# A change to a kernel

A Trainium2 kernel in Tile. Each change is traced through the code before it is run; then its result is given, and at the end why.

## The inputs

From the reference program:

~~~python
D_MODEL = 1024
BATCH = 1
SEQ = 256
DEPTH = 2
CHUNK = 64
HEAD_DIM = 64
N_MIX_HEADS = D_MODEL // HEAD_DIM
MEM_HEADS = 4
SELF_HEADS = N_MIX_HEADS - MEM_HEADS
SWA_KV_HEADS = 3
SWA_GROUP = SELF_HEADS // SWA_KV_HEADS
WINDOW = 128
WINDOW_CHUNKS = WINDOW // CHUNK
ROT_DIM = HEAD_DIM // 4
ROT_HALF = ROT_DIM // 2
ROPE_THETA = 500000.0
FOX_BLOCK = 128
MEM_LEN = 256
D_FF = ((8 * D_MODEL // 3 + 127) // 128) * 128
N_EXPERTS = 8
TOP_K = 2
EXPERT_BLOCK = 128
LN_EPS = 1e-5
NEG = -1e30
ATTN_SCALE = HEAD_DIM ** -0.5
DN_ALPHA = (2.0 * DEPTH) ** 0.25
DN_BETA = (8.0 * DEPTH) ** -0.25
N_SWA_LAYERS = (DEPTH + 1) // 2
N_FOX_LAYERS = DEPTH // 2
SWA_IN = (SELF_HEADS + 2 * SWA_KV_HEADS + MEM_HEADS) * HEAD_DIM
FOX_IN = (3 * SELF_HEADS + MEM_HEADS) * HEAD_DIM + SELF_HEADS
N_META = 16
ROPE_THETA_2 = 10000.0
EPS = 1e-6
A_HEADS = 4
A_DK = 128
A_DV = 128
A_CONV = 4
B_HEADS = 4
B_DH = 128
IDX_HEADS = 8
IDX_DIM = 64
TOPK_MAX = 256
TOPK_DIV = 4
Q_BLOCK = 64
def setup_inputs(seed=0):
    out = dict(first_inputs(seed))
    for name, value in second_inputs(seed + 1).items():
        if name != "x":
            out[name + "_2"] = value
    return out
def setup_inputs(seed=0):
    import zlib
    import numpy as np
    out = dict(_drawn_inputs(seed))
    spreads = {}
    factors = {'attn_sinks': 8.0,
     'a_out_norm_2': 5.472,
     'q_norm_2': 8.0,
     'k_norm_2': 8.0,
     'kidx_norm_2': 4.041,
     'norm_ffn_2': 2.687}
    for name, (base, spread) in spreads.items():
        noise = np.random.default_rng([zlib.crc32(name.encode()), seed]).standard_normal(out[name].shape)
        drawn = base * np.exp(spread * noise) if base else spread * noise
        out[name] = __import__('jax').numpy.asarray(drawn.astype(out[name].dtype))
    for name, factor in factors.items():
        out[name] = (out[name] * factor).astype(out[name].dtype)
    return out
~~~

## The kernel

This version passes the check below. Parts that the changes do not touch are left out, as marked.

~~~python
import math
from contextlib import ExitStack
import numpy as np
import concourse.bass as bass
import concourse.tile as tile
from concourse import mybir
from concourse.bass import ds
F = mybir.dt.float32
R = mybir.dt.float32r
BF = mybir.dt.bfloat16
I32 = mybir.dt.int32
U32 = mybir.dt.uint32
AF = mybir.ActivationFunctionType
OP = mybir.AluOpType
AX = mybir.AxisListType
D = 1024
KB = 8
S = 256
NM = 16
T2 = S + NM
DFF = 2816
FB = DFF // 128
# ... lines 23 to 29 left out
def make_consts():
    p = np.arange(128)
    cols = {}
    cols["ident"] = np.eye(128)
# ... lines 34 to 49 left out
    cols["iota"] = np.tile(p[None, :], (128, 1)) * 1.0
# ... lines 51 to 82 left out
    while b < 128:
        same = (p[:, None] // (2 * b)) == (p[None, :] // (2 * b))
        m = same * ((p[:, None] // b) % 2 == 0) * ((p[None, :] // b) % 2 == 1) * 1.0
        lev.append(m[:, (p // b) % 2 == 1] if b > 1 else -m.T)
# ... lines 87 to 89 left out
    for k, v in cols.items():
        off[k] = (n, v.shape[1])
        n += v.shape[1]
        parts.append(v.astype(np.float32))
    return np.concatenate(parts, 1), off
class Kern:
    def __init__(self, ctx, tc, ins, out, cst, coff, dbg=None, stop=None):
        self.ctx, self.tc, self.nc, self.i, self.out = ctx, tc, tc.nc, ins, out
        self.dbg = dbg or (lambda *a: None)
        self.stop = stop
        ep = ctx.enter_context
        self.cp = ep(tc.tile_pool(name="cst", bufs=1))
        self.ap_ = ep(tc.tile_pool(name="act", bufs=1))
        self.cst_d, self.coff = cst, coff
        self.n_w = self.n_r = 0
# ... lines 105 to 111 stand in the diff
        return self.ps.tile([128, 512], F, tag="pt", name="pt", bufs=self.nps[1])
    def sc(self):
        return self.ps.tile([128, 512], F, tag="sc", name="sc", bufs=self.nps[2])
    def raw(self):
        if self.spare:
            self.n_r += 1
            if self.n_r % 7 > 4:
                return self.idle("xl")
        return self.wp.tile([128, 2048], F, tag="raw", name="raw", bufs=self.nwb[0])
    def ax(self):
        return self.ps.tile([128, 512], F, tag="ax", name="ax", bufs=1)
    def idle(self, tag):
        return self.ap_.tile([128, KB * T2], F, tag=tag, name="raw" + tag, bufs=2 if tag != "xa" else 1)[:, :2048]
    def x_a(self):
        return self.ap_.tile([128, KB, T2], F, tag="xa", name="xa", bufs=1)
    def x_b(self):
        return self.mp.tile([128, KB, S], F, tag="xb", name="xb", bufs=1)
    def pair(self, T=T2):
        h = self.ap_.tile([128, KB, T2], R, tag="xh", name="xh", bufs=2)
        l = self.ap_.tile([128, KB, T2], R, tag="xl", name="xl", bufs=2)
        return h[:, :, :T], l[:, :, :T]
    def split(self, h, l, src, scale=None):
        nc = self.nc
        nc.scalar.activation(h, src, AF.Copy)
        nc.vector.tensor_tensor(l, src, h.bitcast(F), op=OP.subtract)
    def fetch(self, src, kb, c, raw=None):
        raw = self.raw() if raw is None else raw
        self.nc.sync.dma_start(raw[:, :kb * c].rearrange("p (k c) -> p k c", k=kb), src)
        return raw
    def load_w(self, src, kb, c):
        nc = self.nc
        raw = self.ahead.pop(0) if self.ahead else None
        h = self.wp.tile([128, 2048], R, tag="wh", name="wh", bufs=self.nwb[1])
        l = self.wp.tile([128, 2048], R, tag="wl", name="wl", bufs=self.nwb[1])
        n = kb * c
        if raw is None:
            raw = self.fetch(src, kb, c)
# ... lines 149 to 160 stand in the diff
        per = max(1, 2048 // c)
        g = []
        k = 0
        while k < nk:
            n = min(per, nk - k)
            g.append((k, n))
            k += n
        return g
    def linear(self, xs, w, c0, c, blocks, T, evac, tokmajor=(), accs=None, raws=None):
        nc = self.nc
        xh, xl = xs
        nk = xh.shape[1]
        wv = w.rearrange("(k p) c -> p k c", p=128)
        gs = self.kgroups(nk, c)
        fb = []
        for b in blocks:
            if isinstance(b, tuple):
                o, m = b
                fb.append((m, (lambda o, m: (lambda a: a[:, ds(o, m)]))(o, m)))
            else:
                fb.append((128, b))
        units = [("f", i) for i in range(len(fb))]
        for i, (o, m, ev) in enumerate(tokmajor):
            units += [("t", i, tt) for tt in range((T + 127) // 128)]
        ps = {u: self.acc() for u in units} if len(gs) > 1 else {}
        for k0, n in gs:
            wh, wl = self.load_w(wv[:, k0:k0 + n, ds(c0, c)], n, c)
            for u in units:
                if len(gs) == 1:
                    ps[u] = self.acc()
                for j in range(n):
                    k = k0 + j
                    st, sp = k == 0, k == nk - 1
                    if u[0] == "f":
                        m, f = fb[u[1]]
                        o = ps[u][:m, :T]
                        nc.tensor.matmul(o, f(wh[:, j]), xh[:, k], start=st, stop=False)
                        nc.tensor.matmul(o, f(wh[:, j]), xl[:, k], start=False, stop=False)
                        nc.tensor.matmul(o, f(wl[:, j]), xh[:, k], start=False, stop=sp)
                    else:
# ... lines 201 to 204 left out
                        nc.tensor.matmul(o, xh[:, k, ds(t0, tn)], wh[:, j, ds(off, m)], start=st, stop=False)
                        nc.tensor.matmul(o, xl[:, k, ds(t0, tn)], wh[:, j, ds(off, m)], start=False, stop=False)
                        nc.tensor.matmul(o, xh[:, k, ds(t0, tn)], wl[:, j, ds(off, m)], start=False, stop=sp)
# ... lines 208 to 212 left out
    def consts(self):
# ... lines 214 to 219 left out
        self.ident = self.c["ident"]
# ... lines 221 to 224 left out
    def vectors(self):
        nc = self.nc
        self.identb = self.cp.tile([128, 128], BF, name="identb")
        nc.vector.tensor_copy(self.identb, self.ident)
        self.causb = self.cp.tile([128, 128], BF, name="causb")
        nc.vector.tensor_copy(self.causb, self.c["causal"])
        I = self.i
# ... lines 232 to 234 left out
        r = self.ap_.tile([128, T2], F, tag="sq", name="rows", bufs=2)[:, :128]
        o = 0
        vt = self.cp.tile([128, 128], F, name="vec1")
        for name, m in rows1:
            nc.scalar.dma_start(r[o:o + m, :], I[name].rearrange("l (k p) -> (l k) p", p=128))
            self.v[name] = vt[:, o:o + m].rearrange("p (l k) -> p l k", l=2)
            o += m
        p = self.pt()
        nc.tensor.transpose(p[:, :128], r, self.ident)
# ... lines 244 to 247 left out
        r = self.ap_.tile([128, T2], F, tag="sq", name="rows", bufs=2)[:, :128]
        nc.vector.memset(r, 0.0)
        nc.scalar.dma_start(r[:96], I["conv_a_2"].rearrange("l i (k p) -> (l i k) p", p=128))
        for i, name in enumerate(("a_out_norm_2", "q_norm_2", "k_norm_2")):
            nc.scalar.dma_start(r[96 + 2 * i:98 + 2 * i], I[name])
        nc.scalar.dma_start(r[102:104, :64], I["kidx_norm_2"])
        vt = self.cp.tile([128, 128], F, name="vec2")
        p = self.pt()
        nc.tensor.transpose(p[:, :128], r, self.ident)
# ... lines 257 to 259 left out
        for i, name in enumerate(("a_out_norm_2", "q_norm_2", "k_norm_2", "kidx_norm_2")):
            self.vn[name] = vt[:, 96 + 2 * i:98 + 2 * i]
        vt = self.cp.tile([128, 2, 66], F, name="vec3")
        for l in range(2):
            r = self.ap_.tile([128, T2], F, tag="sq", name="rows", bufs=2)[:, :128]
            nc.scalar.dma_start(r[:66], I["conv_ffn_2"][l].rearrange("i (k p) -> (i k) p", p=128))
            p = self.pt()
            nc.tensor.transpose(p[:, :66], r[:66], self.ident[:66, :66])
            nc.vector.tensor_copy(vt[:, l], p[:, :66])
            self.convf.append(vt[:, l].rearrange("p (i k) -> p i k", i=3))
        self.sinks = self.cp.tile([128, 12], F, name="sinks")
        nc.scalar.dma_start(self.sinks, I["attn_sinks"].to_broadcast([128, 12]))
        self.brout = self.cp.tile([128, 8], F, name="brout")
        nc.scalar.dma_start(self.brout, I["b_router"].to_broadcast([128, 8]))
        self.bforg = self.cp.tile([12, 1], F, name="bforg")
        nc.scalar.dma_start(self.bforg, I["b_forget"].rearrange("o h -> h o"))
    def load_T(self, pool, src, name):
        nc = self.nc
        raw = self.raw()
        for t in range(2):
            nc.sync.dma_start(raw[:, ds(t * D, D)], src[ds(t * 128, 128), :])
        return [raw[:, :D], raw[:, D:]]
    def turn(self, toks, xT, xh, xl):
        nc = self.nc
        for t, a in enumerate(toks):
            for g in range(2):
                p = self.pt()
                for b in range(4):
                    nc.tensor.transpose(p[:, ds(b * 128, 128)], a[:, ds((g * 4 + b) * 128, 128)], self.ident)
                pv = p.rearrange("p (b t) -> p b t", b=4)
                o = (slice(None), slice(g * 4, g * 4 + 4), ds(t * 128, 128))
                if xT is not None:
                    nc.vector.tensor_copy(xT[o], pv)
                nc.scalar.activation(xh[o], pv, AF.Copy)
                nc.vector.tensor_tensor(xl[o], pv, xh[o].bitcast(F), op=OP.subtract)
    def rope1(self, pool):
# ... lines 296 to 306 left out
        nc.vector.tensor_scalar(kk, kk, 12582912.0, None, op0=OP.subtract)
# ... lines 308 to 324 left out
    def add_up(self, key, b, i):
        if i == 0:
            self.sums[key] = b
        else:
            a = self.sums[key]
            if i == 1:
                self.sums[key] = self.ap_.tile([128, T2], F, tag="sum" + key, name="sum" + key, bufs=1)[:, :b.shape[1]]
            self.nc.gpsimd.tensor_tensor(self.sums[key], a, b, op=OP.add)
        return self.sums[key]
    def square(self, b, k, n):
        q = self.ap_.tile([128, T2], F, tag="sq", name="sq", bufs=2)[:, :b.shape[1]]
        self.nc.scalar.activation(q, b, AF.Square)
        return q if k >= n else self.add_up("q", q, k)
    def ln_mean(self, z, k, n):
        if k == 0:
            self.lm = self.sc()[:, :S]
        a = self.add_up("z", z[:, k], k) if k < n else z[:, k]
        if k >= n - 1:
            self.nc.tensor.matmul(self.lm, self.c["mean"], a, start=k == max(n - 1, 0), stop=k == KB - 1)
    def layer_norm(self, z, g, b, xh, xl, done=None):
        nc = self.nc
        q = self.pt()[:, :2]
        self.zero(q, True, False)
        for k in range(KB):
            nc.vector.tensor_tensor(z[:, k], z[:, k], self.lm, op=OP.subtract)
# ... lines 350 to 356 left out
        p = self.sc()[:, :S]
        for t in range(2):
            nc.tensor.matmul(p[:, ds(t * 128, 128)], y[:, t:t + 1].to_broadcast([128, 128]), self.ident,
                             start=True, stop=True)
        for k in range(KB):
# ... lines 362 to 365 left out
            if xh is not None:
                nc.vector.tensor_tensor(xl[:, k], z[:, k], xh[:, k].bitcast(F), op=OP.subtract)
            if done:
                done(k)
    def attend(self, pool, qs, ks, vs, outs, nk, extra=None, sink=None):
        nc = self.nc
        P = {}
        for t in range(2):
            n = nk[t] * 128
            for h in range(2):
                p = self.sc()
                pv = p[:, :2 * n].rearrange("p (b k) -> p b k", b=2)
                sl = slice(h * 64, h * 64 + 64)
                for b in range(2):
                    started = extra(t, b, h, pv[:, b], n) if extra else False
                    nc.tensor.matmul(pv[:, b], qs[b][sl, ds(t * 128, 128)], ks(b, h)[:, :n],
# ... lines 382 to 384 left out
                nc.vector.tensor_reduce(mx, pv, axis=AX.X, op=OP.max)
# ... lines 386 to 393 left out
                if sink is not None:
                    nc.vector.tensor_tensor(mx, sink(h), mx, op=OP.subtract)
# ... lines 396 to 401 left out
        for b in range(2):
            pts = []
            for h in range(2):
                p = self.pt()
                segs = {}
                c = 0
                for kt in range(2):
                    for t in range(2):
                        if kt < nk[t]:
                            nc.tensor.transpose(p[:, ds(c, 128)], P[t, h][:, b, ds(kt * 128, 128)], self.ident)
# ... lines 412 to 414 left out
                if h == 0:
                    nc.scalar.activation(pT[:, :c], p[:, :c], AF.Copy)
                else:
                    nc.vector.tensor_copy(pT[:, :c], p[:, :c])
                pts.append(pT)
            o = self.pt()
# ... lines 421 to 426 left out
            self.split(outs[b][0], outs[b][1], o[:, :S])
# ... lines 428 to 431 left out
    def mem_tokens(self, pool):
        toks = self.load_T(pool, self.i["mem"][0], "memt")
        m = self.pair(S)
        self.turn(toks, None, *m)
        self.kmT, self.vm = [], []
        return m
    def mem_k(self, m, i):
        self.kmT.append(self.kvp.tile([128, 2, S], F, name=f"kmT{i}"))
        self.linear(m, self.i["w_mem_kv"][i], 0, 256, TWO, S,
                    lambda b, p: self.nc.scalar.activation(self.kmT[i][:, b], p, AF.Copy))
    def mem_v(self, m, i):
        self.vm.append(self.kvp.tile([128, 2, 256], F, name=f"vm{i}"))
# ... lines 444 to 453 left out
    def layer0(self):
        nc, I, tc = self.nc, self.i, self.tc
        x = self.x_a()[:, :, :S]
        xh, xl = self.pair(S)
        with tc.tile_pool(name="l0", bufs=1) as pool:
            toks = self.load_T(pool, I["x"][0], "xt")
            self.turn(toks, x, xh, xl)
# ... lines 461 to 466 left out
            w = I["w_in_swa"][0]
# ... lines 468 to 471 left out
            def rope(dsts, p, n=128):
                t = pool.tile([128, S], F, tag="rt", name="rt", bufs=2)[:n]
                u = pool.tile([128, S], F, tag="ru", name="ru", bufs=3)[:n]
                nc.scalar.activation(t, p, AF.Copy)
                r = self.pt()[:n, :S]
# ... lines 477 to 491 left out
            self.linear((xh, xl), w, 0, 512, [(b * 128, 128) for b in range(4)], S,
                        lambda b, p: rope([qT[:, b]], p))
            self.linear((xh, xl), w, 512, 384, [(0, 128), (128, 128), (256, 128)], S, ev2)
            self.linear((xh, xl), w, 896, 256, [(0, 64)], S,
                        lambda b, p: rope([(kT[lo, 2], 0), (kT[hi, 2], 0)], p, 64),
                        tokmajor=[(64, 192, lambda t, p: nc.vector.tensor_copy(v[:, t], p))])
            self.linear((xh, xl), w, 1152, 256, [(0, 128), (128, 128)], S,
                        lambda b, p: nc.scalar.activation(qm[:, b], p, AF.Copy))
# ... lines 500 to 518 left out
        self.residual(z, x, I["w_out"][0], (ah, al))
        self.mem_v(mem, 1)
        xh, xl = self.pair(S)
        self.layer_norm(z, self.v["ln_attn_g"][:, 0], self.v["ln_attn_b"][:, 0], xh, xl)
# ... lines 523 to 525 left out
        with tc.tile_pool(name="f0", bufs=1) as pool:
            gh = pool.tile([128, FB, S], R, name="gh")
            gl = pool.tile([128, FB, S], R, name="gl")
            w = I["w_ffn_in"][0]
            for j in range(0, FB, 4):
                nb = min(4, FB - j)
                sa = [pool.tile([128, S], F, tag="sa", name="sa", bufs=5) for _ in range(nb)]
                self.linear((xh, xl), w, j * 128, nb * 128, [(b * 128, 128) for b in range(nb)], S,
                            lambda b, p: nc.scalar.activation(sa[b], p, AF.Silu))
                def ev(b, p):
                    nc.vector.tensor_tensor(sa[b], sa[b], p, op=OP.mult)
                    self.split(gh[:, j + b], gl[:, j + b], sa[b])
                self.linear((xh, xl), w, DFF + j * 128, nb * 128, [(b * 128, 128) for b in range(nb)], S, ev)
            self.residual(z, x, I["w_ffn_out"][0], (gh, gl))
        xh, xl = self.pair(S)
        self.layer_norm(z, self.v["ln_ffn_g"][:, 0], self.v["ln_ffn_b"][:, 0], xh, xl)
        self.dbg("xf0", z)
        return z, xh, xl
    def layer1(self, x, xh, xl):
        nc, I, tc = self.nc, self.i, self.tc
        with tc.tile_pool(name="l1", bufs=1) as pool:
            w = I["w_in_fox"][0]
# ... lines 548 to 551 left out
            wf = pool.tile([128, KB, 12], F, name="wf")
            nc.scalar.dma_start(wf, w[:, 2560:2572].rearrange("(k p) c -> p k c", p=128))
            wfh = pool.tile([128, KB, 12], R, name="wfh")
            wfl = pool.tile([128, KB, 12], R, name="wfl")
            self.split(wfh, wfl, wf)
            pf = self.pt()[:12, :S]
            n = 0
            for k in range(KB):
                for a, b in ((wfh, xh), (wfh, xl), (wfl, xh)):
# ... lines 561 to 566 left out
            nc.vector.scalar_tensor_tensor(s, lf, 0.0, a, op0=OP.min, op1=OP.subtract)
# ... lines 568 to 570 left out
            cum = pool.tile([108, S], R, name="cumhl")
            nc.vector.memset(cum.bitcast(F), 0.0)
            for o in (0, 64):
                nc.scalar.activation(cum[o:o + 12], lf, AF.Copy)
                nc.vector.tensor_tensor(cum[o + 32:o + 44], lf, cum[0:12].bitcast(F), op=OP.subtract)
            fselr = pool.tile([108, 12 * 128], R, name="fselr")
# ... lines 577 to 580 left out
            cp = lambda d: (lambda b, p: nc.scalar.activation(d(b), p, AF.Copy))
            four = [(b * 128, 128) for b in range(4)]
            self.linear((xh, xl), w, 0, 512, four, S, cp(lambda b: qT[:, b]))
            self.linear((xh, xl), w, 512, 512, four, S, cp(lambda b: qT[:, 4 + b] if b < 2 else kT[:, b - 2]))
            self.linear((xh, xl), w, 1024, 512, four, S, cp(lambda b: kT[:, 2 + b]))
            self.linear((xh, xl), w, 1536, 512, [], S, None,
                        tokmajor=[(0, 512, lambda t, p: nc.vector.tensor_copy(v[:, t, :512], p))])
            ah, al = self.pair(S)
            for b0 in range(0, 6, 2):
                if b0 == 4:
                    self.linear((xh, xl), w, 2048, 512, [(256, 128), (384, 128)], S, cp(lambda b: qm[:, b]),
# ... lines 592 to 604 left out
        self.residual(z, x, I["w_out"][1], (ah, al))
        xh, xl = self.pair(S)
        self.layer_norm(z, self.v["ln_attn_g"][:, 1], self.v["ln_attn_b"][:, 1], xh, xl)
        self.dbg("xa1", z)
        return z, xh, xl
# ... lines 610 to 612 left out
        nc.scalar.activation(u, u, AF.Exp, scale=-1.0)
        nc.vector.tensor_scalar(s, u, 2.0, None, op0=OP.add)
        nc.vector.reciprocal(s, s)
        nc.vector.tensor_tensor(s, s, u, op=OP.mult)
        nc.vector.tensor_tensor(u, s, s, op=OP.mult)
        nc.vector.tensor_scalar(out, u, 2.0 / 17, 2.0 / 15, op0=OP.mult, op1=OP.add)
        for c in (13, 11, 9, 7, 5, 3, 1):
            nc.vector.tensor_tensor(out, out, u, op=OP.mult)
            nc.vector.tensor_scalar(out, out, 2.0 / c, None, op0=OP.add)
        nc.vector.tensor_tensor(out, out, s, op=OP.mult)
    def moe(self, x, xh, xl):
        nc, I, tc = self.nc, self.i, self.tc
        c = self.c
        with tc.tile_pool(name="moe", bufs=1) as pool:
            raws = [None] * 5 + [self.idle(t) for t in ("xl", "xh", "xa")] + [self.pair_y(pool, F).rearrange("p a c -> p (a c)")]
            self.ahead = [self.fetch(*a, r) for a, r in zip(self.in_tiles(I["w_exp_in"][0, :1]), raws)]
            self.spare = True
            wr = pool.tile([128, KB, 8], F, name="wr")
            nc.scalar.dma_start(wr, I["w_router"][0].rearrange("(k p) c -> p k c", p=128))
            w2 = pool.tile([128, KB, 16], R, name="wr2")
            self.split(w2[:, :, :8], w2[:, :, 8:], wr)
            p = self.sc()[:16, :S]
            for k in range(KB):
# ... lines 636 to 655 stand in the diff
            t8 = lambda name, dt=F, n=8: pool.tile([128, 2, n], dt, name=name)
            sel, gate, pos, lg, m8, ixf, e2 = (t8(n) for n in ("sel", "gate", "pos", "lg", "m8", "ixf", "e2"))
            ix, w4 = t8("ix", U32), t8("w4", n=4)
            b8 = lambda a: a.to_broadcast([128, 2, 8])
            tt = nc.vector.tensor_tensor
            tt(lg, p[:, :, :8], b8(self.brout[:, None, :]), op=OP.add)
            tt(lg, lg, p[:, :, 8:], op=OP.add)
            for t in range(2):
                nc.vector.max(m8[:, t], lg[:, t])
                nc.vector.max_index(ix[:, t], m8[:, t], lg[:, t])
            nc.vector.tensor_copy(ixf, ix)
            tt(w4[:, :, 0:1], m8[:, :, 1:2], m8[:, :, 0:1], op=OP.subtract)
# ... lines 668 to 672 left out
            tt(gate, i8, b8(ixf[:, :, 0:1]), op=OP.is_equal)
            tt(e2, i8, b8(ixf[:, :, 1:2]), op=OP.is_equal)
            tt(sel, gate, e2, op=OP.add)
            tt(gate, gate, b8(w4[:, :, 2:3]), op=OP.mult)
            tt(e2, e2, b8(w4[:, :, 3:4]), op=OP.mult)
            tt(gate, gate, e2, op=OP.add)
            p = self.sc()[:, :16].rearrange("p (t k) -> p t k", t=2)
            for t in range(2):
                if t:
                    nc.tensor.matmul(p[:, t], c["ones"], sel[:, 0], start=True, stop=False)
                nc.tensor.matmul(p[:, t], c["ustrict"], sel[:, t], start=t == 0, stop=True)
# ... lines 684 to 701 stand in the diff
            most = pool.tile([1, 1], F, name="most")
            nc.vector.tensor_reduce(most, q[:1], axis=AX.X, op=OP.max)
            mosti = pool.tile([1, 1], I32, name="mosti")
# ... lines 705 to 710 stand in the diff
                    gc = pool.tile([128, 2, 1], F, name="gc")
# ... lines 712 to 718 stand in the diff
        return h
    def last_norm(self, h):
        z = h[:, :, NM:]
        for k in range(KB):
# ... lines 723 to 758 stand in the diff
        wiv = wi.rearrange("o (k p) c -> p (o k) c", p=128)
        for j in range(0, FB, 4):
            w = min(4, FB - j) * 128
# ... lines 762 to 772 stand in the diff
            ab = []
            for base in (0, DFF):
                a = self.acc()[:, :w]
                ab.append(a)
                for k0, n in self.kgroups(KB, w):
# ... lines 778 to 796 stand in the diff
        gh, gl = gT
        xe, ohT, gs = got
        ys = [self.acc() for _ in range(2)]
        wov = wo.rearrange("o (k p) c -> p (o k) c", p=128)
        for k0 in range(0, FB, 2):
            wh, wl = self.load_w(wov[:, k0:k0 + 2, :], 2, D)
            for q in range(2):
                k = k0 + q
                for h in range(2):
                    o = ds(h * 512, 512)
                    nc.tensor.matmul(ys[h], gh[:, k], wh[:, q, o], start=k == 0, stop=False)
                    nc.tensor.matmul(ys[h], gl[:, k], wh[:, q, o], start=False, stop=False)
                    nc.tensor.matmul(ys[h], gh[:, k], wl[:, q, o], start=False, stop=k == FB - 1)
        yp = self.pair_y(pool)
        yh, yl = yp[:, 0], yp[:, 1]
        for h in range(2):
            o = ds(h * 512, 512)
            nc.scalar.activation(yh[:, o], ys[h], AF.Copy, scale=gs)
            nc.vector.scalar_tensor_tensor(yl[:, o], ys[h], gs, yh[:, o].bitcast(F), op0=OP.mult, op1=OP.subtract)
        for b in range(0, KB, 2):
            p = self.sc()
            for j in range(2):
                o = p[:, ds(j * 256, 256)]
                nc.tensor.matmul(o, yh[:, ds((b + j) * 128, 128)], ohT, start=True, stop=False)
                nc.tensor.matmul(o, yl[:, ds((b + j) * 128, 128)], ohT, start=False, stop=True)
            pv = p.rearrange("p (j t) -> p j t", j=2)
            if x is None:
                nc.vector.tensor_tensor(y[:, b:b + 2], y[:, b:b + 2], pv, op=OP.add)
            else:
                nc.vector.scalar_tensor_tensor(y[:, b:b + 2], x[:, b:b + 2], ALPHA, pv, op0=OP.mult, op1=OP.add)
    def consts2(self, pool):
        nc, I = self.nc, self.i
# ... lines 829 to 832 left out
        self.selhl = pool.tile([128, 8], R, name="selhlr")
# ... lines 834 to 845 left out
        for l in range(2):
            nc.sync.dma_start(self.dtb[:, l], I["dt_bias_2"][l:l + 1].to_broadcast([128, 4]))
            nc.sync.dma_start(self.nA[:, l], I["a_log_2"][l:l + 1].to_broadcast([128, 4]))
# ... lines 849 to 852 left out
    def meta(self, h, raw):
        nc = self.nc
        nc.sync.dma_start(raw[:NM, :D], self.i["meta_tokens_2"])
        p = self.pt()
        for k in range(KB):
            nc.tensor.transpose(p[:, ds(k * NM, NM)], raw[:NM, ds(k * 128, 128)], self.ident[:NM, :NM])
        nc.vector.tensor_copy(h[:, :, :NM], p[:, :KB * NM].rearrange("p (k t) -> p k t", k=KB))
    def store(self, h):
        nc = self.nc
        for t in range(2):
            raw = self.raw()
            for g in range(2):
                p = self.pt()
                for b in range(4):
                    nc.tensor.transpose(p[:, ds(b * 128, 128)], h[:, g * 4 + b, ds(NM + t * 128, 128)], self.ident)
                if g:
                    nc.vector.tensor_copy(raw[:, ds(g * 512, 512)], p)
                else:
                    nc.scalar.activation(raw[:, ds(g * 512, 512)], p, AF.Copy)
            nc.sync.dma_start(self.out[0, ds(t * 128, 128), :], raw[:, :D])
# ... lines 873 to 889 left out
    def stat(self, h, k):
        nc = self.nc
        if k == 0:
            self.st = self.sc()[:, :3]
            self.zero(self.st, True, False)
        sq = self.square(h[:, k], k, 7)
        for c, (t0, tn) in enumerate(CH) if k >= 7 - 1 else ():
            nc.tensor.matmul(self.st[:tn, c:c + 1], sq[:, ds(t0, tn)], self.c["mean"][:, :1], start=False, stop=False)
        if k == KB - 1:
# ... lines 899 to 901 left out
    def ready(self, h, k, g):
# ... lines 903 to 906 left out
        nc.scalar.activation(a, h[:, k], AF.Copy, scale=g[:, k:k + 1])
        nc.vector.scalar_tensor_tensor(b, h[:, k], g[:, k:k + 1], a.bitcast(F), op0=OP.mult, op1=OP.subtract)
        self.stat(h, k)
    def rms(self):
# ... lines 911 to 913 left out
        q = self.sc()[:, :T2]
        for c, (t0, tn) in enumerate(CH):
            nc.tensor.matmul(q[:, ds(t0, tn)], self.ry[:tn, c:c + 1].to_broadcast([tn, 128]), self.ident[:tn, :tn],
                             start=True, stop=True)
        self.rq = self.ap_.tile([128, T2], F, tag="sumz", name="rq", bufs=1)
        nc.scalar.activation(self.rq, q, AF.Copy)
    def normed(self, h, g):
        nc = self.nc
        nh, nl = self.pair()
        for k in range(KB):
            t = self.ap_.tile([128, T2], F, tag="sq", name="sq", bufs=2)
            nc.vector.tensor_tensor(t, h[:, k], self.rq, op=OP.mult)
            nc.scalar.activation(nh[:, k], t, AF.Copy, scale=g[:, k:k + 1])
            nc.vector.scalar_tensor_tensor(nl[:, k], t, g[:, k:k + 1], nh[:, k].bitcast(F),
                                           op0=OP.mult, op1=OP.subtract)
# ... lines 929 to 937 left out
    def mlp(self, l, h):
        nc, I = self.nc, self.i
# ... lines 940 to 942 left out
        w = I["w_up_2"][l]
        Tg, Tn = T2 - t0, T2 - t1
        pad = t0 + 2 - t1
        with self.tc.tile_pool(name="f2", bufs=1) as pool:
            gh = pool.tile([128, FB, Tn], R, name="gh")
            gl = pool.tile([128, FB, Tn], R, name="gl")
            for j in range(0, FB, 2):
                sa = [pool.tile([128, Tn], F, tag="sa", name="sa", bufs=5) for _ in range(2)]
                def ev1(b, p):
# ... lines 952 to 954 left out
                    nc.scalar.activation(r[:, pad:], p, AF.Copy)
# ... lines 956 to 960 left out
                def ev2(b, p):
                    nc.vector.tensor_tensor(sa[b], sa[b], p, op=OP.mult)
                    self.split(gh[:, j + b], gl[:, j + b], sa[b])
# ... lines 964 to 972 left out
            for c in range(4):
                self.linear((gh, gl), I["w_down_2"][l], c * 256, 256, TWO, Tn, lambda b, p: ev(c * 2 + b, p))
    def mixer(self, l, h):
        nc, I = self.nc, self.i
        self.rms()
        w = I["w_in_2"][l]
        t0 = NM - 2 if l else 0
        Tn = T2 - t0
        with self.tc.tile_pool(name="mx", bufs=1) as pool:
            self.mxp = pool
            n = self.normed(h, self.v["norm_mix_2"][:, l])
            qk = self.ap_.tile([128, KB, T2], F, tag="xh", name="qk", bufs=2)
            bi = self.ap_.tile([128, KB, T2], F, tag="xl", name="bi", bufs=2)
# ... lines 986 to 988 left out
            def conv(d, p, i):
                r = pool.tile([128, 3 + T2], F, tag="cr", name="cr", bufs=2)
                nc.gpsimd.memset(r[:, :3], 0.0)
                nc.scalar.activation(r[:, 3:], p, AF.Copy)
                nc.scalar.activation(d, p, AF.Copy, scale=cw[:, 3, i:i + 1])
# ... lines 994 to 996 left out
            def part(j0):
                for j in (j0, j0 + 2):
                    ev = lambda b, p: conv(qk[:, j + b], p, j + b)
                    first = j == 4
                    self.linear(self.hg if first else n, w, j * 128, 256, TWO, T2, self.scaled(pool, ev) if first else ev)
                return self.delta_norm(qk, j0, pool)
            def keys():
                rw = self.rows(part(4), pool, self.pt())
                for j in range(4):
                    p = self.pt()[:, :T2]
# ... lines 1007 to 1024 left out
            ob = pool.tile([128, KB, Tn], R, name="ob")
# ... lines 1026 to 1033 left out
            oa = self.ap_.tile([128, KB, T2], R, tag="xh", name="oa", bufs=2)[:, :, :Tn]
# ... lines 1035 to 1081 left out
    def gates(self, l, n, w, pool):
        nc, I = self.nc, self.i
# ... lines 1084 to 1087 left out
        wh = pool.tile([128, KB, 16], R, name="wsh")
        wl = pool.tile([128, KB, 16], R, name="wsl")
# ... lines 1090 to 1096 left out
        gs = pool.tile([128, T2], F, tag="vf", name="vf", bufs=2)[:16]
# ... lines 1098 to 1130 left out
        nc.vector.tensor_scalar(tm["be"], tm["be"], 0.5, 0.5, op0=OP.mult, op1=OP.add)
# ... lines 1132 to 1144 left out
    def t2(self, pool, name, c, bufs, cols=None):
# ... lines 1146 to 1164 left out
    def deltanet(self, l, qk, Bv, tm, pool):
        nc = self.nc
        t2 = lambda name, c, bufs, cols=None: self.t2(pool, name, c, bufs, cols)
        pt = lambda m, n: self.pt()[:m, :4 * n].rearrange("p (j s) -> p j s", j=4)
# ... lines 1169 to 1178 left out
                nc.vector.scalar_tensor_tensor(M[c][:, j], p[:, j], col("be", c, j), De[c][:, j],
                                               op0=OP.mult, op1=OP.mult)
# ... lines 1181 to 1231 left out
        for c, sl, n in cs:
            Z = Bv[:n, c]
            if c:
                p = pt(n, 128)
# ... lines 1236 to 1241 left out
            p = pt(n, 128)
# ... lines 1243 to 1245 left out
            nc.scalar.activation(vn[c], p, AF.Copy)
            if c < 2:
                p = pt(128, 128)
# ... lines 1249 to 1258 left out
        for c, sl, n in cs:
            o = pool.tile([128, 4, 128], F, tag="A", name="A", bufs=1)[:n]
            if c:
                p = pt(n, 128)
                for j in range(4):
                    nc.tensor.matmul(p[:, j], qk[:, j, sl], St[c][:, j], start=True, stop=True)
                for j in range(4):
                    nc.scalar.activation(o[:, j], p[:, j], AF.Copy, scale=col("rqe", c, j))
            p = pt(n, 128)
# ... lines 1268 to 1276 left out
            for j in range(4):
                sq = self.ap_.tile([128, T2], F, tag="sq", name="sq", bufs=2)[:, :128]
# ... lines 1279 to 1282 left out
            p = pt(128, n)
            for j in range(4):
                nc.tensor.transpose(p[:, j], o[:, j], self.ident[:n, :n])
            nc.scalar.activation(qk[:, :4, sl], p, AF.Copy, scale=self.hgain[:, l:l + 1])
    def sparse(self, l, n, w, bi, tm, pool, ob, t0):
# ... lines 1288 to 1292 left out
        def normed(ss, d, p, i, gain):
            np_ = p.shape[0]
            n = ss.shape[1] // 3
            sq = self.ap_.tile([128, T2], F, tag="sq", name="sq", bufs=2)[:np_]
            nc.scalar.activation(sq, p, AF.Square)
            nc.scalar.activation(d, p, AF.Copy, scale=gain[:np_])
            for c, (t0, tn) in enumerate(CH):
                nc.tensor.matmul(ss[:tn, c * n + i:c * n + i + 1], sq[:, ds(t0, tn)], self.c["ones1"][:np_],
                                 start=True, stop=True)
        def rope(x, half, dst=None):
# ... lines 1303 to 1306 left out
            for p0 in range(0, np_, half):
                a, b = slice(p0, p0 + half), slice(p0 ^ half, (p0 ^ half) + half)
                nc.vector.tensor_tensor(u[b], x[a], bc(sn, a), op=OP.mult)
            nc.gpsimd.tensor_tensor(x, x, bc(cs, slice(0, np_)), op=OP.mult)
# ... lines 1311 to 1320 left out
        self.linear(n, w, 2824, 256, TWO, T2, lambda b, p: nc.scalar.activation(bi[:, 4 + b], p, AF.Copy))
        rope(bi[:, 4:6], 32)
        sk = sums(self.sc(), 3)
        def ev(b, p):
            if b < 2:
                nc.scalar.activation(bi[:, 6 + b], p, AF.Copy)
# ... lines 1327 to 1330 left out
        rw = self.rows(inverses(sk, 64), pool, self.sc())
        p = self.sc()[:64, :T2]
# ... lines 1333 to 1337 left out
        for t in range(2):
# ... lines 1339 to 1341 left out
            first = True
            for b0 in (0, 2):
                for hh in range(2):
                    s_ = slice(hh * 64, hh * 64 + 64)
                    p = self.sc()[:, :2 * m].rearrange("p (b k) -> p b k", b=2)
# ... lines 1347 to 1351 left out
                    for b in range(2):
                        hd = (b0 + b) * 2 + hh
                        iw = tm["iw"][:, 1 + t, hd:hd + 1]
                        if first:
# ... lines 1356 to 1358 left out
                        first = False
# ... lines 1360 to 1367 left out
            bms.append(bm)
        ss = sums(self.ax(), 15)
        def ev(b, p):
            if b == 0:
                normed(ss, bk, p, 4, g["k_norm_2"])
            else:
                bv = pool.tile([128, T2], F, tag="vf", name="vf", bufs=2)
                nc.scalar.activation(bv, p, AF.Copy)
                self.to_tokens(bv, lambda c: vk[:CH[c][1], c], self.sc())
# ... lines 1377 to 1385 left out
        rw = self.rows(y3[:, :, 4:5], pool, self.sc())
        p = self.sc()[:, :T2]
# ... lines 1388 to 1392 left out
        p = self.sc()[:NM, :64].rearrange("p (j k) -> p j k", j=4)
# ... lines 1394 to 1399 left out
        nc.vector.tensor_tensor(pe, p, b3(sm[:, 0]), op=OP.subtract)
# ... lines 1401 to 1405 left out
        p = self.sc()[:NM, :64]
        for j in range(4):
            nc.tensor.transpose(p[:, ds(j * NM, NM)], pe[:, j], self.ident[:NM, :NM])
        pT = pool.tile([NM, 64], F, name="pTm")
        nc.vector.tensor_copy(pT, p)
        def out(p, q0):
            o = ds(max(q0 - t0, 0), p.shape[2])
            self.split(ob[:, :4, o], ob[:, 4:, o], p)
        p = self.sc()[:, :64]
        nc.tensor.matmul(p, vk[:NM, 0], pT, start=True, stop=True)
        out(p.rearrange("p (j t) -> p j t", j=4)[:, :, t0:], 0)
        for t in range(2):
# ... lines 1418 to 1421 left out
            for j in range(4):
                p = self.sc()[:, :m]
# ... lines 1424 to 1432 left out
                pes.append(pe)
            po = self.sc()
            segs = [(0, NM)] + [(NM + i * 128, 128) for i in range(t + 1)]
            for si, (k0, kn) in enumerate(segs):
                p = self.sc()
                for j in range(4):
                    nc.tensor.transpose(p[:kn, ds(j * 128, 128)], pes[j][:, ds(k0, kn)], self.ident)
                pT = pool.tile([128, 512], F, tag="s2", name="s2", bufs=2)[:kn]
                nc.scalar.activation(pT, p[:kn], AF.Copy)
                nc.tensor.matmul(po, vk[:kn, si], pT, start=si == 0, stop=si == len(segs) - 1)
            out(po.rearrange("p (j t) -> p j t", j=4), q0)
    def run(self):
        tc = self.tc
        psum = lambda name: tc.tile_pool(name=name, bufs=1, space=bass.MemoryType.PSUM)
        with ExitStack() as sb:
            with psum("ps") as self.ps:
                with tc.tile_pool(name="wp", bufs=1) as self.wp:
                    self.nwb, self.nps = (5, 3), (4, 2, 2)
                    self.consts()
                    with tc.tile_pool(name="mp", bufs=1) as self.mp:
                        with tc.tile_pool(name="kv", bufs=1) as self.kvp:
                            x, xh, xl = self.layer0()
                            if self.stop == 0:
                                return
                            x, xh, xl = self.layer1(x, xh, xl)
                            if self.stop == 1:
                                return
# ... lines 1460 to 1466 stand in the diff
                    return
            with psum("ps2") as self.ps:
                self.nps = 3, 2, 2
                for l in range(2):
                    self.mixer(l, h)
                    self.dbg(f"hm{l}", h)
                    if self.stop == 3 + 2 * l:
                        return
                    self.mlp(l, h)
                    self.dbg(f"hf{l}", h)
# ... lines 1477 to 1479 left out
_INS = ["x", "mem", "positions", "w_in_swa", "attn_sinks", "w_in_fox", "b_forget", "w_mem_kv", "w_out",
        "ln_attn_g", "ln_attn_b", "w_ffn_in", "w_ffn_out", "w_router", "b_router", "w_exp_in", "w_exp_out",
# ... lines 1482 to 1506 left out
~~~

## The check

Each version is built for the chip and then run in the instruction-level simulator with its race detector on. The run must end, and the outputs must be finite and agree with the reference within bounds. A version can fail by a data race, a semaphore race, a deadlock, NaN or inf, wrong values, a read of memory that it has not written, or a refusal by the build. The simulator fills memory that was never written with NaN and refuses most reads of bytes that still belong to an earlier tile. Tile gives a tile its slot at its first write; tiles of one tag take their slots in the order in which the code first writes them, while other ready work may be reordered; a deadlock over slots is found when the kernel is built.

## Change 1, to the kernel above

~~~diff
--- before.py
+++ after.py
@@ -105,7 +105,7 @@
         self.spare = False
         self.ahead = []
         self.sums = {}
-        self.piece, self.pool_w = (1024, 1024), 0
+        self.piece = 1024, 1024
     def acc(self):
         return self.ps.tile([128, 512], F, tag="acc", name="acc", bufs=self.nps[0])
     def pt(self):
@@ -149,12 +149,9 @@
         for i in range(0, n, self.piece[0]):
             o = slice(i, min(i + self.piece[0], n))
             nc.scalar.activation(h[:, o], raw[:, o], AF.Copy)
-        m = n - int(self.pool_w * n) // 128 * 128
-        for i in range(0, m, self.piece[1]):
-            o = slice(i, min(i + self.piece[1], m))
+        for i in range(0, n, self.piece[1]):
+            o = slice(i, min(i + self.piece[1], n))
             nc.vector.tensor_tensor(l[:, o], raw[:, o], h[:, o].bitcast(F), op=OP.subtract)
-        if m < n:
-            nc.gpsimd.tensor_tensor(l[:, m:n], raw[:, m:n], h[:, m:n].bitcast(F), op=OP.subtract)
         return (h[:, :n].rearrange("p (k c) -> p k c", k=kb),
                 l[:, :n].rearrange("p (k c) -> p k c", k=kb))
     def kgroups(self, nk, c):
@@ -636,20 +633,15 @@
                 o = [(p, w2[:, k], xh[:, k]), (p[:8], w2[:, k, :8], xl[:, k])]
                 for i, a in enumerate(o if k == 0 else o[::-1]):
                     nc.tensor.matmul(*a, start=k == 0 and i == 0, stop=k == KB - 1 and i == 1)
-            lT = pool.tile([16, S], F, name="lT")
+            lT = pool.tile([128, S], R, tag="ohT", name="ohT", bufs=3)[:16].bitcast(F)
             nc.scalar.activation(lT, p, AF.Copy)
             xt = [pool.tile([128, 2, D], R, name=f"xt{i}") for i in range(2)]
-            for i, a in enumerate((xh, xl)):
-                for g in range(2):
-                    for t in range(2):
-                        p = self.pt()
-                        for b in range(4):
-                            nc.tensor.transpose(p[:, ds(b * 128, 128)],
-                                                a[:, g * 4 + b, ds(t * 128, 128)].bitcast(F), self.ident)
-                        if t:
-                            nc.vector.tensor_copy(xt[i][:, t, ds(g * 512, 512)], p)
-                        else:
-                            nc.scalar.activation(xt[i][:, t, ds(g * 512, 512)], p, AF.Copy)
+            for g in range(2):
+                for t in range(2):
+                    p = self.pt()
+                    for b in range(4):
+                        nc.tensor.transpose(p[:, ds(b * 128, 128)], x[:, g * 4 + b, ds(t * 128, 128)], self.ident)
+                    self.split(*(a[:, t, ds(g * 512, 512)] for a in xt), p)
             p = self.sc()[:, :32].rearrange("p (t k) -> p t k", t=2)
             for t in range(2):
                 nc.tensor.transpose(p[:, t], lT[:, ds(t * 128, 128)], self.ident[:16, :16])
@@ -684,18 +676,19 @@
             nc.vector.scalar_tensor_tensor(pos, p, 1.0, sel, op0=OP.add, op1=OP.mult)
             nc.vector.tensor_scalar(pos, pos, -1.0, None, op0=OP.add)
             pg = lambda e: (pos[:, :, e:e + 1], gate[:, :, e:e + 1])
-            got = self.gather(pool, xt, *pg(0), True)
+            pairs = lambda e: [pg(e), pg(e + 1)]
+            got = self.gather(pool, xt, pairs(0), True)
+            self.piece = 2048, 2048
             for e in range(8):
-                self.pool_w = 0.25
-                nxt = []
-                gT = self.expert_in(pool, got[0], I["w_exp_in"][0, e:e + 1],
-                                    lambda: nxt.append(self.gather(pool, xt, *pg(e + 1))) if e < 7 else None)
+                now = got[e % 2]
+                gT = self.expert_in(pool, now[0], I["w_exp_in"][0, e:e + 1])
+                if e % 2 and e < 7:
+                    got = self.gather(pool, xt, pairs(e + 1))
                 if e == 0:
                     h = self.x_a()
                     y = h[:, :, NM:]
                     self.meta(h, self.pair_y(pool, F)[:, 0])
-                self.expert_out(pool, gT, got, I["w_exp_out"][0, e:e + 1], y, None if e else x)
-                got = nxt[0] if nxt else None
+                self.expert_out(pool, gT, now, I["w_exp_out"][0, e:e + 1], y, None if e else x)
             q = self.pt()[:, :8]
             for t in range(2):
                 nc.tensor.matmul(q, c["ones"], sel[:, t], start=t == 0, stop=t == 1)
@@ -705,6 +698,7 @@
             nc.vector.tensor_copy(mosti, most)
             most = nc.values_load(mosti, min_val=0, max_val=S)
             self.spare = False
+            self.piece = 1024, 1024
             with tc.If(most > 128):
                 with tc.For_i(0, 8) as e:
                     pc = pool.tile([128, 2, 1], F, name="pc")
@@ -712,7 +706,7 @@
                     nc.vector.tensor_copy(pc, pos[:, :, ds(e, 1)])
                     nc.vector.tensor_copy(gc, gate[:, :, ds(e, 1)])
                     nc.vector.tensor_scalar(pc, pc, -128.0, None, op0=OP.add)
-                    got = self.gather(pool, xt, pc, gc)
+                    got, = self.gather(pool, xt, [(pc, gc)])
                     gT = self.expert_in(pool, got[0], I["w_exp_in"][0, ds(e, 1)])
                     self.expert_out(pool, gT, got, I["w_exp_out"][0, ds(e, 1)], y)
             self.dbg("y", y)
@@ -723,36 +717,41 @@
             self.ln_mean(z, k, 0)
         self.layer_norm(z, self.v["ln_ffn_g"][:, 1], self.v["ln_ffn_b"][:, 1], None, None, lambda k: self.ready(h, k, self.v["norm_mix_2"][:, 0]))
         self.dbg("xf1", z)
-    def gather(self, pool, xt, pos, gate, first=False):
+    def gather(self, pool, xt, of, first=False):
         nc, c = self.nc, self.c
-        oh = pool.tile([128, 2, 128], R, tag="oh", name="oh", bufs=2)
+        w = 128 * len(of)
+        oh = pool.tile([128, 2, 256], R, tag="oh", name="oh", bufs=1)
         for t in range(2):
-            nc.vector.tensor_scalar(oh[:, t], c["iota"], pos[:, t], None, op0=OP.is_equal)
-        xe = self.ap_.tile([128, KB, T2], R, tag="xh", name="xe", bufs=2)
-        xe = [xe[:, :, ds(i * 128, 128)] for i in range(2)]
-        for b in range(0, KB, 4):
+            for i, (pos, _) in enumerate(of):
+                nc.vector.tensor_scalar(oh[:, t, ds(i * 128, 128)], c["iota"], pos[:, t], None, op0=OP.is_equal)
+        xe = [self.ap_.tile([128, KB, T2], R, tag="xh", name="xe", bufs=2) for _ in range(2)]
+        for b in range(0, KB, 2):
             for i in range(2):
                 p = self.acc() if first else self.sc()
-                for j in range(4):
+                for j in range(2):
                     for t in range(2):
-                        nc.tensor.matmul(p[:, ds(j * 128, 128)], xt[i][:, t, ds((b + j) * 128, 128)], oh[:, t],
+                        nc.tensor.matmul(p[:, ds(j * w, w)], xt[i][:, t, ds((b + j) * 128, 128)], oh[:, t, :w],
                                          start=t == 0, stop=t == 1)
-                o = xe[i][:, b:b + 4]
-                pv = p.rearrange("p (j t) -> p j t", j=4)
+                o = xe[i][:, b:b + 2, :w]
+                pv = p[:, :2 * w].rearrange("p (j t) -> p j t", j=2)
                 if i:
                     nc.vector.tensor_copy(o, pv)
                 else:
                     nc.scalar.activation(o, pv, AF.Copy)
-        ohT = pool.tile([128, 256], R, tag="ohT", name="ohT", bufs=2)
-        p = self.sc()
-        for t in range(2):
-            nc.tensor.transpose(p[:, ds(t * 128, 128)], oh[:, t].bitcast(F), self.ident)
-        gs = pool.tile([128, 1], F, tag="gs", name="gs", bufs=2)
-        for t in range(2):
-            nc.tensor.matmul(p[:, 256:257], oh[:, t].bitcast(F), gate[:, t], start=t == 0, stop=t == 1)
-        nc.vector.tensor_copy(ohT, p[:, :256])
-        nc.vector.tensor_copy(gs, p[:, 256:257])
-        return xe, ohT, gs
+        got = []
+        for i, (_, gate) in enumerate(of):
+            o = oh[:, :, ds(i * 128, 128)]
+            ohT = pool.tile([128, 256], R, tag="ohT", name="ohT", bufs=3)
+            p = self.sc()
+            for t in range(2):
+                nc.tensor.transpose(p[:, ds(t * 128, 128)], o[:, t].bitcast(F), self.ident)
+            gs = pool.tile([128, 1], F, tag="gs", name="gs", bufs=3)
+            for t in range(2):
+                nc.tensor.matmul(p[:, 256:257], o[:, t].bitcast(F), gate[:, t], start=t == 0, stop=t == 1)
+            nc.vector.tensor_copy(ohT, p[:, :256])
+            nc.vector.tensor_copy(gs, p[:, 256:257])
+            got.append(([a[:, :, ds(i * 128, 128)] for a in xe], ohT, gs))
+        return got
     def pair_y(self, pool, dt=R):
         return pool.tile([128, 2, D], dt, tag="yp", name="yp", bufs=1)
     def in_tiles(self, wi):
@@ -762,11 +761,17 @@
             for base in (0, DFF):
                 for k0, n in self.kgroups(KB, w):
                     yield wiv[:, k0:k0 + n, ds(base + j * 128, w)], n, w
-    def expert_in(self, pool, xe, wi, mid=None):
+    def expert_in(self, pool, xe, wi):
         nc = self.nc
         gh = pool.tile([128, FB, 128], R, tag="egh", name="egh", bufs=1)
         gl = pool.tile([128, FB, 128], R, tag="egl", name="egl", bufs=1)
         tiles = self.in_tiles(wi)
+        def turn(j, nb, g):
+            p = self.pt()
+            for b in range(nb):
+                nc.tensor.transpose(p[:, ds(b * 128, 128)], g[:, ds(b * 128, 128)], self.ident)
+            self.split(gh[:, j:j + nb], gl[:, j:j + nb], p[:, :nb * 128].rearrange("p (j t) -> p j t", j=nb))
+        last = None
         for j in range(0, FB, 4):
             nb = min(4, FB - j)
             w = nb * 128
@@ -778,19 +783,16 @@
                     wh, wl = self.load_w(*next(tiles))
                     for q in range(n):
                         k = k0 + q
-                        nc.tensor.matmul(a, xe[0][:, k, :128], wh[:, q], start=k == 0, stop=False)
-                        nc.tensor.matmul(a, xe[1][:, k, :128], wh[:, q], start=False, stop=False)
-                        nc.tensor.matmul(a, xe[0][:, k, :128], wl[:, q], start=False, stop=k == KB - 1)
+                        nc.tensor.matmul(a, xe[0][:, k], wh[:, q], start=k == 0, stop=False)
+                        nc.tensor.matmul(a, xe[1][:, k], wh[:, q], start=False, stop=False)
+                        nc.tensor.matmul(a, xe[0][:, k], wl[:, q], start=False, stop=k == KB - 1)
+                if last and not base:
+                    turn(*last)
             g = pool.tile([128, 512], F, tag="eg", name="eg", bufs=2)
             nc.scalar.activation(g[:, :w], ab[0], AF.Silu)
             nc.vector.tensor_tensor(g[:, :w], g[:, :w], ab[1], op=OP.mult)
-            p = self.pt()
-            for b in range(nb):
-                nc.tensor.transpose(p[:, ds(b * 128, 128)], g[:, ds(b * 128, 128)], self.ident)
-            pv = p[:, :w].rearrange("p (j t) -> p j t", j=nb)
-            self.split(gh[:, j:j + nb], gl[:, j:j + nb], pv)
-            if j == 8 and mid:
-                mid()
+            last = j, nb, g
+        turn(*last)
         return gh, gl
     def expert_out(self, pool, gT, got, wo, y, x=None):
         nc = self.nc
@@ -1460,7 +1462,6 @@
                         h = self.moe(x, xh, xl)
                 self.wp = sb.enter_context(tc.tile_pool(name="wp2", bufs=1))
                 self.nwb = 3, 2
-                self.piece, self.pool_w = (1024, 1024), 0
                 self.consts2(self.wp)
                 self.last_norm(h)
                 if self.stop == 2:
~~~

### Trace

1. The diff, hunk by hunk.
 - `__init__` drops `pool_w`. `load_w` drops the gpsimd share of the `wl` subtraction, so vector does all of it.
 - `moe`: `lT` moves to tag "ohT" (bufs 3). `xt` is now built from transposes of `x` through `split`. The expert loop gathers two experts at a time, and `piece` becomes 2048 and later 1024.
 - The `For_i` body calls `gather` with one pair.
 - `gather`: "oh" becomes [128,2,256] with bufs 1. `xe` becomes two tiles of tag "xh" in place of one. Each PSUM tile holds two blocks of width w. "ohT" and "gs" have bufs 3, and a list is returned.
 - `expert_in`: `mid` is gone, the transposes lag one group behind, and `xe[i][:, k]` replaces `xe[i][:, k, :128]`.
 - `run` drops the reset of `piece`.

2. Removal of `pool_w`. The attribute was read in `load_w` and set in `__init__`, `moe` and `run`; all those places are in the diff and all are removed. With n = 2048 and piece 2048 each loop makes one trip over 0:2048, and with piece 1024 two trips, so `h` and `l` are fully written. `piece` is back at (1024, 1024) before the `If`, so the removed line in `run` set nothing new. Closed.

3. `lT` in tag "ohT". `pool.tile([128, S], R, ...)[:16].bitcast(F)` is 16 partitions of 256 fp32, written by `nc.scalar.activation(lT, p, AF.Copy)` before the transposes read `lT[:, ds(t * 128, 128)]`. Three slots: `lT` takes one and the two `ohT` of the first gather take the others. The next gather's first `ohT` needs the slot of `lT`, long finished. Its second needs the `ohT` of expert 0, whose reader is `expert_out` of e = 0, coded before the gather at e = 1. Closed.

4. `xt` from `x`. The earlier code transposed `xh` and `xl` separately; now `p` holds the transposed `x`, and `split` puts the rounded value in `xt[0]` and the rest in `xt[1]`. The sum is the same value to the split's precision provided `x` is what `xh`, `xl` represent; layer1 returns `z, xh, xl`, and the printed tail of `layer_norm` forms `xl` from `z` and `xh`. `x` itself is still read later as `x[:, b:b + 2]` in `expert_out` for e = 0, so it is live and written. In `split` the read of PSUM by scalar and by vector is on one tile and Tile orders it. Closed.

5. `gather` shapes. For a pair w = 256: `p[:, ds(j * w, w)]` for j = 0, 1 covers columns 0:512, one bank of 2 KiB. Blocks b = 0, 2, 4, 6 fill `xe[i][:, b:b + 2, :256]`. Each j is a two-matmul group with its own start, closed before the next j starts, so a later start does not spoil an open group. For one pair w = 128 and `p[:, :256]` is read. `oh` is written for every column used. The shapes hold.

6. Slots of tag "xh". Does the second `xe` tile find one? Tag "xh" has bufs=2 at every use: `pair`, `idle`, `gather`, and `qk` and `oa` in `mixer`. On entry to `moe`, one slot holds the `xh` that layer1's last `layer_norm` wrote. At the top of `moe`:
 `raws = [None] * 5 + [self.idle(t) for t in ("xl", "xh", "xa")] + [...]`
 followed by `self.fetch(*a, r)`, which writes each by DMA. So the idle "xh" tile takes the second slot. Its data is weight tile number 6, counting from 0 (0 to 4 in "raw", 5 in idle "xl", 6 in idle "xh").

7. When is each of those two released? The router matmuls read `xh[:, k]`, and nothing printed after them does, so that slot goes to the first `xe`. The idle "xh" tile is read only when `load_w` pops tile 6 from `self.ahead`, inside `expert_in` for e = 0. That call stands after `got = self.gather(pool, xt, pairs(0), True)`.

8. Can tile 6 be consumed before the second `xe` is written? In `in_tiles`, w = 512 gives `per` = 4, so `kgroups(8, 512)` is two groups, with two bases: tiles 0 to 3 belong to j = 0 and tiles 4 to 7 to j = 4. Tile 6 is split into the seventh `wh` and `wl` of this expert. `run` sets `self.nwb, self.nps = (5, 3), (4, 2, 2)`, and no printed line changes it before `moe` returns, so "wh" and "wl" have 3 slots. Tiles 0, 1, 2 fill them. Tile 3 needs the slot of tile 0, which is released only after
 `nc.tensor.matmul(a, xe[1][:, k], wh[:, q], start=False, stop=False)`
 for k = 0 to 3. That matmul reads `xe[1]`.

9. The chain closes on itself. `xe[1]` cannot be first written until a slot of "xh" is free. One is held by `xe[0]`, which the expert's matmuls still read; the other by idle weight tile 6. Tile 6 cannot be read into `wh` until tiles 0 to 3 have been released in turn, tile 0 first. Tile 0 waits for matmuls that read `xe[1]`. Reordering does not help: tiles of "wh" are first written in code order, and the fetch into idle "xh" precedes the gather in code order.

10. Was this cycle absent before? The old `gather` made one "xh" tile and cut it in two with `ds(i * 128, 128)`, so the first gather needed only the slot of layer1's `xh`. The next gather, via `mid` at j == 8, came after tile 6 had been loaded in the j == 4 group. The new code doubles the demand before that load.

11. Remaining places. Later gathers at e = 1, 3, 5 come after `expert_in` of the odd expert in code, so both `xe` are free by then. "oh" with bufs 1 is read only within its own gather. `turn(*last)` runs for each group: j = 0 to 16 inside the loop and j = 20 (nb 2) after it, so all 22 blocks of `gh` are filled. "eg" with bufs 2 holds the current and the previous group. All close.

12. Weighing. Values, shapes and the other tags hold. The "xh" cycle of steps 6 to 9 does not depend on the schedule, and a deadlock over slots is found at the build. The forecast is a deadlock in the first gather, at the second `xe` tile.

Verdict before the run: it deadlocks (chance of passing: 4 in 100).

### Result

The version deadlocked.

~~~text
DeadlockException: Deadlock detected!
Tile yp_5862 (needed by I-5863, InstDMACopy from kernel.py::857) is waiting for a slot of tag 'yp' (without tag= or offset=, a tile's tag is its name) of pool 'moe' (bufs=1); all of that tag's slots are held by yp_5209.
Tile wh_5439 (needed by I-5441, InstActivation from kernel.py::151) is waiting for a slot of tag 'wh' (without tag= or offset=, a tile's tag is its name) of pool 'wp' (bufs=3); all of that tag's slots are held by wh_5390, wh_5406, wh_5423.
Tile raw_5619 (needed by I-5620, InstDMACopy from kernel.py::139) is waiting for a slot of tag 'raw' (without tag= or offset=, a tile's tag is its name) of pool 'wp' (bufs=5); all of that tag's slots are held by raw_5216, raw_5218, raw_5553, raw_5579, raw_5597.
Tile rawxl_5663 (needed by I-5664, InstDMACopy from kernel.py::139) is waiting for a slot of tag 'xl' of pool 'act' (bufs=2); all of that tag's slots are held by rawxl_5206, rawxl_5637.
Tile xe_5320 (needed by I-5332, InstTensorCopy from kernel.py::738) is waiting for a slot of tag 'xh' of pool 'act' (bufs=2); all of that tag's slots are held by rawxh_5207, xe_5319.
Tile acc_5389 (needed by I-5394, InstMatmult from kernel.py::786) is waiting for a slot of tag 'acc' (without tag= or offset=, a tile's tag is its name) of pool 'ps' (bufs=4); all of that tag's slots are held by acc_5327, acc_5339, acc_5351, acc_5363.
Tile oh_8110 (needed by I-8111, InstTensorScalarPtr from kernel.py::726) is waiting for a slot of tag 'oh' (without tag= or offset=, a tile's tag is its name) of pool 'moe' (bufs=1); all of that tag's slots are held by oh_6595.
If the tiles on a line above must be live at the same time, raise bufs= for their tag or give some of them another tag.
  line 1505, in kernel: nc, arrays = build(inputs)
  line 1498, in build: with tile.TileContext(nc) as tc:
~~~

## Trying a fix

Steps 6 to 9 already found this fault. In the message, `xe_5320`, needed at line 738, waits for tag 'xh' (bufs=2), held by `rawxh_5207` and `xe_5319`; `wh_5439` is the blocked split. Dropping the prefetch into "xh" frees a slot without enlarging the pool or splitting the paired gather.

~~~diff
--- before.py
+++ after.py
@@ -622,5 +622,5 @@
         c = self.c
         with tc.tile_pool(name="moe", bufs=1) as pool:
-            raws = [None] * 5 + [self.idle(t) for t in ("xl", "xh", "xa")] + [self.pair_y(pool, F).rearrange("p a c -> p (a c)")]
+            raws = [None] * 5 + [self.idle(t) for t in ("xl", "xa")] + [self.pair_y(pool, F).rearrange("p a c -> p (a c)")]
             self.ahead = [self.fetch(*a, r) for a, r in zip(self.in_tiles(I["w_exp_in"][0, :1]), raws)]
             self.spare = True
~~~

The first `xe` takes the free "xh" slot and the second takes that of layer1's `xh` once the router matmuls end, so neither waits for a weight tile. `zip` then prefetches eight tiles in unchanged order, and the ninth goes through `raw()`. "xa" and "yp" are still consumed before their next writers. The remaining risks are a second fault behind this one, in rounding or in left-out lines, and the space total; the patch adds no tile. Chance of passing: 87 in 100.

The patched version passed the check.

The pass confirms that the patched version builds, orders its slots and agrees with the reference in the simulator; it was not run on a chip. It cures the slot cycle and leaves the paired gather whole. It gives up the prefetch of one weight tile into the idle "xh" slot, so eight tiles are fetched ahead where there were nine. The change's other hunks passed only together.

## Why change 1 failed

The rule, from the message and the code: live tiles of one tag may not outnumber its slots, and the reader that would free a slot must not itself depend on the tile that waits for that slot. Before the change, `gather` cut one "xh" tile in two with `ds(i * 128, 128)`, so that tile and the idle weight tile fitted in `bufs=2`, and the next gather was coded after that weight tile's reader.

On a chip. The build stops while the instructions are being ordered, so no program exists and nothing reaches a chip.

The trace in hindsight. Steps 6 to 9 decided it, and they hold. The trace left out one link of the ring: the first gather uses `self.acc()`, and on the message's list all four "acc" slots are held, likely by PSUM tiles whose copies wait for `xe[1]`, so even expert 0's first accumulator lacks a bank; step 8's wait on `xe[1]` reaches the same stop. The result bears out step 9's claim that reordering does not help. The closings in steps 3 and 11 are borne out as far as the patched version, which keeps those lines, shows.

To carry over. When a change takes one more tile of a tag than before, count every live holder of that tag, prefetched data lent its slots included, and check whether that data's reader can run only once the new tile has been written, be it through its operands or through the slots of another tag.
